# A change to a kernel

A Trainium2 kernel in raw Bass. Each change is traced through the code before it is run; then its result is given, and at the end why.

## The inputs

From the reference program:

~~~python
D_MODEL = 2048
BATCH = 1
SEQ = 256
DEPTH = 1
MIX_WIDTH = D_MODEL
ATTN_WIDTH = MIX_WIDTH // 2
SSM_WIDTH = MIX_WIDTH - ATTN_WIDTH
ATTN_HEAD_DIM = 128
ATTN_HEADS = ATTN_WIDTH // ATTN_HEAD_DIM
MOBA_BLOCK = 256
MOBA_TOPK = 3
Q_CHUNK = 32
SSM_HEAD_DIM = 64
SSM_HEADS = SSM_WIDTH // SSM_HEAD_DIM
SSM_GROUPS = 2
SSM_HEADS_PER_GROUP = SSM_HEADS // SSM_GROUPS
SSM_STATE = 128
SSM_CONV = 4
SSD_CHUNK = 128
XBC_WIDTH = SSM_WIDTH + 2 * SSM_GROUPS * SSM_STATE
IN_COLS = 3 * ATTN_WIDTH + SSM_WIDTH + XBC_WIDTH + SSM_HEADS
SPLIT_POINTS = (ATTN_WIDTH, 2 * ATTN_WIDTH, 3 * ATTN_WIDTH,
                3 * ATTN_WIDTH + SSM_WIDTH, 3 * ATTN_WIDTH + SSM_WIDTH + XBC_WIDTH)
D_FF = 5632
FFN_CONV = 3
EPS = 1e-6
ATTN_WIDTH_2 = D_MODEL // 2
HEAD_DIM_ATTN = 128
N_HEADS_ATTN = ATTN_WIDTH_2 // HEAD_DIM_ATTN
DILATION_PATTERNS = ((128, 1), (512, 4), (2048, 16))
RET_WIDTH = D_MODEL // 2
N_HEADS_RET = 4
RET_V_DIM = RET_WIDTH // N_HEADS_RET
RET_CHUNK = 128
def setup_inputs(seed=0):
    out = dict(first_inputs(seed))
    for name, value in second_inputs(seed + 1).items():
        if name != "x":
            out[name + "_2"] = value
    return out
def setup_inputs(seed=0):
    import zlib
    import numpy as np
    out = dict(_drawn_inputs(seed))
    spreads = {}
    factors = {'norm1_w': 2.876,
     'q_norm_w': 8.0,
     'k_norm_w': 8.0,
     'ssm_conv_b': 3.1,
     'ssm_norm_w': 4.646,
     'norm2_w': 4.511,
     'ffn_conv_b': 4.483,
     'norm_gain_2': 8.0,
     'b_ada_2': 4.977,
     'ret_decay_logit_f_2': 21.984,
     'final_gain_2': 23.03,
     'ret_decay_logit_b_2': 26.032}
    for name, (base, spread) in spreads.items():
        noise = np.random.default_rng([zlib.crc32(name.encode()), seed]).standard_normal(out[name].shape)
        drawn = base * np.exp(spread * noise) if base else spread * noise
        out[name] = __import__('jax').numpy.asarray(drawn.astype(out[name].dtype))
    for name, factor in factors.items():
        out[name] = (out[name] * factor).astype(out[name].dtype)
    return out
~~~

## The kernel

This version passes the check below. Parts that the changes do not touch are left out, as marked.

~~~python
from contextlib import ExitStack
import concourse.bass as bass
from concourse import mybir
F32 = mybir.dt.float32
F32R = mybir.dt.float32r
ALU = mybir.AluOpType
ACT = mybir.ActivationFunctionType
AX_X = mybir.AxisListType.X
P = 128
S = 256
D = 2048
DT = D // P
EPS = 1e-6
# ... lines 14 to 17 left out
FF_GROUPS = FF_TILES // 4
RET_HEADS = 4
RAW = 8
SPLIT = 4
LEAD = 4
B_IN, B_OUT, B_FF = 0, 11, 15
B_IN2 = B_FF + 3 * FF_GROUPS
B_OUT2 = B_IN2 + 14
BLOCKS = B_OUT2 + 4
G_IN, G_OUT, G_FF = 0, 11, 15
G_IN2 = G_FF + 6 * FF_GROUPS
G_OUT2 = G_IN2 + 14
# ... lines 30 to 35 left out
OUT_UNITS = ([(0, k) for k in range(6)] + [(1, k) for k in range(6)] + [(0, 6), (0, 7), (1, 6), (1, 7)]
             + [(2, k) for k in range(8)] + [(3, k) for k in range(8)])
# ... lines 38 to 49 left out
def build(nc, xT, weights, w_dt, w_ada, c_rows, params, const1, const2, outT):
    ctx = ExitStack()
    with ctx:
        at = [(nc.sbuf_base + 127) // 128 * 128]
# ... lines 54 to 62 left out
        def sem(name):
            return ctx.enter_context(nc.semaphore(name))
        X, _ = place("X", [P, DT, S])
        raw, _ = place("raw", [P, RAW, 1024])
        whi, _ = place("whi", [P, SPLIT, 1024], F32R)
        wlo, _ = place("wlo", [P, SPLIT, 1024], F32R)
        at[0] += 192
        gh, _ = place("gh", [P, DT, S], F32R)
        at[0] += 0
        gl, _ = place("gl", [P, DT, S], F32R)
# ... lines 73 to 75 left out
        rb, _ = place("rb", [P, S])
        small, _ = place("small", [P, 512])
        modT, _ = place("modT", [P, 48])
        ones, ident, tri, ident32 = cst[:, 0:P], cst[:, P:2 * P], cst[:, 2 * P:3 * P], cst[:, 3 * P:]
# ... lines 80 to 91 left out
        SQX1, _ = place("SQX1", [P, 2, 4, S], offset=area + 1024 * Q0)
# ... lines 93 to 101 left out
        SQY = [buf[:, :, :, :].rearrange("p a b s -> p (a b) s") for buf in (PTS1, SB1)]
# ... lines 103 to 107 left out
        ah, o = place("ah", [P, 4, S], F32R, offset=o)
        al, o = place("al", [P, 4, S], F32R, offset=o)
        SQX2, o = place("SQX2", [P, 2, 4, S], offset=o)
        ah2, o = place("ah2", [P, 4, S], F32R, offset=o)
        al2, o = place("al2", [P, 4, S], F32R, offset=o)
        TH, _ = place("TH", [P, 8, S], offset=area)
# ... lines 114 to 118 left out
        VS2, o = place("VS2", [P, 2, 2, P], offset=o)
        assert o <= nc.sbuf_usable_end, (o, nc.sbuf_usable_end)
        E12 = SB2
        SQR = c2[:, 2:4, :, :]
        SQX4, _ = place("SQX4", [P, 2, 4, S], offset=ada_at)
# ... lines 124 to 129 stand in the diff
        s_raw = [sem(f"s_raw{j}") for j in range(RAW)]
        s_hi = sem("s_hi")
        s_lo = sem("s_lo")
        s_used = sem("s_used")
        s_warm = sem("s_warm")
        s_evac = sem("s_evac")
        s_gh, s_gl = sem("s_gh"), sem("s_gl")
        s_mask, s_wdt, s_c2, s_out = sem("s_mask"), sem("s_wdt"), sem("s_c2"), sem("s_out")
        s_ready = sem("s_ready")
        s_sq, s_sum, s_ss, s_root, s_rb = (sem("s_sq"), sem("s_sum"), sem("s_ss"), sem("s_root"), sem("s_rb"))
        s_dve, s_act = sem("s_dve"), sem("s_act")
        s_base, s_tap, s_silu = sem("s_base"), sem("s_tap"), sem("s_silu")
        s_fbase, s_ftap, s_fsilu, s_prod, s_ah, s_al = (sem("s_fbase"), sem("s_ftap"), sem("s_fsilu"),
                                                       sem("s_prod"), sem("s_ah"), sem("s_al"))
        s_wdth, s_wdtl, s_dtp = sem("s_wdth"), sem("s_wdtl"), sem("s_dtp")
        s_sp, s_spe, s_spl, s_la = sem("s_sp"), sem("s_spe"), sem("s_spl"), sem("s_la")
        s_nsq, s_nr, s_nrt, s_qk = sem("s_nsq"), sem("s_nr"), sem("s_nrt"), sem("s_qk")
        s_vt, s_sc, s_pt, s_pv = sem("s_vt"), sem("s_sc"), sem("s_pt"), sem("s_pv")
        s_vs, s_exp, s_pts, s_ahi, s_alo = sem("s_vs"), sem("s_exp"), sem("s_pts"), sem("s_ahi"), sem("s_alo")
        s_sb, s_nm, s_pn, s_gated = sem("s_sb"), sem("s_nm"), sem("s_pn"), sem("s_gated")
        s_ac, s_at, s_nb, s_cb, s_cbm = sem("s_ac"), sem("s_at"), sem("s_nb"), sem("s_cb"), sem("s_cbm")
        s_xt, s_xd, s_z = sem("s_xt"), sem("s_xd"), sem("s_z")
        s_r, s_e, s_ex, s_m, s_y, s_yo = sem("s_r"), sem("s_e"), sem("s_ex"), sem("s_m"), sem("s_y"), sem("s_yo")
        s_ysq, s_ysum, s_yrt, s_yn = sem("s_ysq"), sem("s_ysum"), sem("s_yrt"), sem("s_yn")
        s_c, s_adaw = sem("s_c"), [sem("s_adaw0"), sem("s_adaw1")]
        s_ada, s_mt, s_crow = sem("s_ada"), sem("s_mt"), sem("s_crow")
        s_zs = sem("s_zs")
        s_dtr, s_dts, s_or = sem("s_dtr"), sem("s_dts"), sem("s_or")
        s_de, s_dm, s_rvt, s_rvs, s_rsc, s_rm, s_ro = (sem("s_de"), sem("s_dm"), sem("s_rvt"), sem("s_rvs"),
                                                      sem("s_rsc"), sem("s_rm"), sem("s_ro"))
# ... lines 160 to 165 stand in the diff
            for j in range(RAW):
                if j < len(X_PARTS):
                    part = slice(*X_PARTS[j])
                    sp.dma_start(X[:, part, :], xT[:, part, :]).then_inc(s_x[j], 16)
                sp.dma_start(raw[:, j, :], weights[j, :, :]).then_inc(s_raw[j], 16)
            with sp.Fori(1, BLOCKS) as i:
                for j in range(RAW):
# ... lines 173 to 180 stand in the diff
        def _(pool):
            pool.wait_ge(s_gh, DT)
            pool.dma_start(c_act[:, :], c_rows).then_inc(s_crow, 16)
            pool.wait_ge(s_evac, G_OUT + 2)
            for b in range(2):
                pool.dma_start(ada_w[:, b, :], w_ada[b, :, :]).then_inc(s_adaw[b], 16)
            with pool.Fori(1, ADA_TILES // 2) as i:
                for b in range(2):
# ... lines 189 to 194 stand in the diff
            def link(ins):
                links[0] += 1
                ins.then_inc(s_act, 1)
                act.wait_ge(s_act, links[0])
            def split(blk, j):
                blk, j = blk + j // RAW, j % RAW
                act.wait_ge(s_raw[j], blk * 16 + 16)
                act.wait_ge(s_used, blk * RAW + j + 1)
                act.activation(whi[:, j % SPLIT, :], raw[:, j, :], ACT.Copy).then_inc(s_hi, 1)
            def group(blk):
                for j in range(8):
# ... lines 206 to 222 stand in the diff
            act.dma_start(prm[:, :], params).then_inc(s_prm, 16)
            act.dma_start(cst[:, :], const1[:, 0:3 * P + 32]).then_inc(s_cst, 16)
            act.wait_ge(s_prm, 16)
            act.activation(small[:, 240:241], col("eps"), ACT.Copy).then_inc(s_warm, 1)
            for u in range(DT // 2):
# ... lines 228 to 230 left out
                for t in (2 * u, 2 * u + 1):
                    act.activation(gh[:, t, :], X[:, t, :], ACT.Copy, scale=col("norm1", t)).then_inc(s_gh, 1)
                if u < 4:
                    split(B_IN, u)
# ... lines 235 to 239 left out
            def ssm_base(g, t):
# ... lines 241 to 244 left out
                act.activation(conv_acc[:, t, :], U[:, 4 * g + t, 3:3 + S], ACT.Identity,
                               bias=col("ssm_conv", w), scale=col("ssm_conv", w + 4)).then_inc(s_base, 1)
# ... lines 247 to 260 left out
            def head_root(h):
# ... lines 262 to 264 left out
                act.activation(SB1[:, h % 2, :, :], PS[:, 6 + h % 2, :].rearrange("p (c d) -> p c d", c=2), ACT.Sqrt,
                               bias=col("eps"), scale=1.0 / P).then_inc(s_nrt, 1)
            def attention(step, h, layer):
                H = layer * HEADS + h
                SB, PTS, VS = (SB2, PTS2, VS2) if layer else (SB1, PTS1, VS1)
# ... lines 270 to 371 left out
            def ffn_base(i, val):
                src, dst = (UV, CV) if val else (UG, CG)
                for t in range(4):
                    k = (i * 4 + t + (FF_TILES if val else 0)) * 4 + AT["ffn_conv"]
                    act.activation(dst[:, t, :], src[:, t, 2:2 + S], ACT.Identity, bias=prm[:, bass.ds(k, 1)],
                                   scale=prm[:, bass.ds(k + 3, 1)]).then_inc(s_fbase, 1)
# ... lines 378 to 392 left out
            def ffn(i):
                blk = i * 3 + (B_FF - 1)
                grp = i * 6 + (G_FF - 4)
# ... lines 396 to 400 left out
                for j in range(4, 8):
                    split(blk, LEAD + j)
                split(blk + 1, LEAD)
                act.wait_ge(s_evac, grp + 3)
                ffn_base(i, False)
                for j in range(1, 8):
                    split(blk + 1, LEAD + j)
                split(blk + 2, LEAD)
                act.wait_ge(s_evac, grp + 4)
                ffn_base(i, True)
                for j in range(1, 8):
                    split(blk + 2, LEAD + j)
                    if i is last and j == 4:
                        ffn_silu(i)
                    if i is last and j == 7:
                        ffn_hi(i, ah2)
            last = FF_GROUPS - 1
            with act.Fori(1, last) as i:
# ... lines 419 to 433 stand in the diff
                    gate_silu(QB, ZA2 + 4 * (n - 16), G_IN2 + 2 + 2, s_zs)
                if n in (32, 33):
                    gate_silu(QB, ZR2 + 4 * (n - 32), G_IN2 + 4 + 2, s_zs)
                if n in (36, 38, 40, 42):
# ... lines 438 to 442 left out
                    for k in range(2):
                        act.activation(E12[:, k, :, :], c2[:, 2 + k, :, :], ACT.Exp,
                                       scale=small[:, 248 + 4 * k + r:249 + 4 * k + r]).then_inc(s_de, 1)
                for r in range(RET_HEADS):
                    step = n - (RET0 + 2 * r)
                    if step == 0:
# ... lines 449 to 451 left out
                        act.activation(PTS2[:, r % 2, :, :], PS[:, 4, :].rearrange("p (c d) -> p c d", c=2),
                                       ACT.Copy).then_inc(s_rvs, 1)
# ... lines 454 to 459 left out
                    if step == 5:
                        act.wait_ge(s_rsum, r + 1)
                        act.activation(VS2[:, r % 2, :, :], PS[:, 7, 0:S].rearrange("p (c d) -> p c d", c=2), ACT.Sqrt,
                                       bias=col("eps"), scale=1.0 / S).then_inc(s_rrt, 1)
                if 0 <= n - (IN2_SLOTS - 8) < 6:
                    act.wait_ge(s_ry, 2 * RET_HEADS)
                    act.wait_ge(s_gated, 4)
                    converted(n - (IN2_SLOTS - 8), QB, ZR2, ZA2)
# ... lines 468 to 474 stand in the diff
                    act.activation(QB[:, 4 * g:4 * g + 4, :], acc_tiles((G_IN2 + g) % 2), ACT.Copy).then_inc(s_evac, 1)
                slot2(n)
            for s in range(32):
                if s < 28:
                    split(B_OUT2, LEAD + s)
                slot2(IN2_SLOTS + s)
                if s in (13, 15, 23, 31):
                    c = (13, 15, 23, 31).index(s)
# ... lines 483 to 489 stand in the diff
            def link(ins):
                links[0] += 1
                ins.then_inc(s_dve, 1)
                dve.wait_ge(s_dve, links[0])
            def split(blk, j):
                blk, j = blk + j // RAW, j % RAW
                dve.wait_ge(s_hi, blk * RAW + j + 1)
                dve.tensor_tensor(wlo[:, j % SPLIT, :], raw[:, j, :], whi[:, j % SPLIT, :].bitcast(F32),
                                  ALU.subtract).then_inc(s_lo, 1)
            def group(blk):
                for j in range(8):
                    split(blk, LEAD + j)
            def finished(last, grp):
                dve.wait_ge(s_used, last + 1 + SPLIT)
                dve.wait_ge(s_evac, grp + 2)
            def add_to_x(last, grp, par, first):
                finished(last, grp)
                x = X[:, first:first + 4, :]
                dve.tensor_tensor(x, acc_tiles(par), x, ALU.add).then_inc(s_evac, 1)
            def scaled_lo(base, name, first, end):
                for t in range(first, end):
                    dve.wait_ge(s_gh, base + t + 1)
# ... lines 512 to 521 stand in the diff
            dve.sem_inc(s_evac, 2)
            dve.wait_ge(s_prm, 16)
            for u in range(DT // 2):
                for t in (2 * u, 2 * u + 1):
                    dve.wait_ge(s_gh, t + 1)
                    dve.scalar_tensor_tensor(gl[:, t, :], X[:, t, :], col("norm1", t), gh[:, t, :].bitcast(F32),
                                             ALU.mult, ALU.subtract).then_inc(s_gl, 1)
                if u < 4:
                    split(B_IN, u)
            dve.memset(U[:, :, 0:3], 0.0).then_inc(s_ready, 1)
            def ssm_evac(g):
                finished(8 * (B_IN + g) + 7, G_IN + g)
                dve.wait_ge(s_rb, 1)
                dve.tensor_tensor(U[:, 4 * g:4 * g + 4, 3:3 + S], acc_tiles((G_IN + g) % 2),
                                  rb[:, :].unsqueeze(1).to_broadcast([P, 4, S]), ALU.mult).then_inc(s_evac, 1)
# ... lines 537 to 640 left out
            def attention(step, h, layer):
                H = layer * HEADS + h
                SB = SB2 if layer else SB1
# ... lines 644 to 667 left out
                if step == 5 and layer:
                    dve.wait_ge(s_pv, H + 1)
                    z = QB[:, ZA2 + h, :]
                    dve.tensor_tensor(z, PS[:, 6, 0:S], z, ALU.mult).then_inc(s_gated, 1)
                    if h >= 4:
                        dve.wait_ge(s_gated, h + 1)
                        dve.wait_ge(s_ahi, H - 3)
                        dve.tensor_tensor(gl[:, 8 + h, :], z, gh[:, 8 + h, :].bitcast(F32), ALU.subtract).then_inc(s_gl, 1)
                if step == 5 and not layer and h >= 4:
                    dve.wait_ge(s_ahi, h + 1)
                    dve.tensor_tensor(gl[:, 8 + h, :], PS[:, 6, 0:S], gh[:, 8 + h, :].bitcast(F32),
                                      ALU.subtract).then_inc(s_gl, 1)
# ... lines 680 to 682 left out
                    if 0 <= step < 6:
                        attention(step, h, layer)
            def converted(k, before, buf, a, b):
                src = a + 2 * k if k < 4 else b + 2 * (k - 4)
                dve.wait_ge(s_gh, before + k + 1)
# ... lines 688 to 695 stand in the diff
                if n == 6:
                    inverse_root(0)
                    dve.wait_ge(s_rb, 1)
                    dve.wait_ge(s_ready, 1)
                g, j = n // 8 - 1, n % 8
# ... lines 701 to 749 left out
            def ffn_evac(last, grp, par, dst):
                finished(last, grp)
                dve.tensor_tensor(dst[:, :, 2:2 + S], acc_tiles(par), rb[:, :].unsqueeze(1).to_broadcast([P, 4, S]),
                                  ALU.mult).then_inc(s_evac, 1)
            def ffn_taps(i, val, t):
                src, dst = (UV, CV) if val else (UG, CG)
# ... lines 756 to 758 left out
                dve.scalar_tensor_tensor(dst[:, t, :], src[:, t, 1:1 + S], prm[:, bass.ds(k + 2, 1)], dst[:, t, :],
                                         ALU.mult, ALU.add).then_inc(s_ftap, 1)
                dve.wait_ge(s_ftap, i * 16 + (2 * (n + t) + 1))
                dve.scalar_tensor_tensor(dst[:, t, :], src[:, t, 0:S], prm[:, bass.ds(k + 1, 1)], dst[:, t, :],
                                         ALU.mult, ALU.add).then_inc(s_ftap, 1)
            def ffn_product(i):
                dve.wait_ge(s_fsilu, i + 1)
                dve.wait_ge(s_ftap, i * 16 + 16)
                dve.tensor_tensor(CG[:, :, :], CG[:, :, :], CV[:, :, :], ALU.mult).then_inc(s_prod, 1)
# ... lines 768 to 774 stand in the diff
            ffn_evac(8 * B_FF + 7, G_FF, G_FF % 2, UG)
            split(B_FF + 1, LEAD)
            for j in range(1, 8):
                split(B_FF + 1, LEAD + j)
                if 2 <= j < 6:
                    ffn_taps(0, False, j - 2)
            ffn_evac(8 * B_FF + 15, G_FF + 1, (G_FF + 1) % 2, UV)
            for t in range(4):
                ffn_taps(0, True, t)
            last = FF_GROUPS - 1
            def ada_tile(i, k):
                dve.wait_ge(s_adaw[k % 2], i * (16 * ADA_STEP // 2) + (16 * (k // 2 + 1) - 16 * ADA_STEP // 2))
                w = ada_w[:, k % 2, :]
                dve.scalar_tensor_tensor(w, w, 1.0, c_act[:, :], ALU.mult, ALU.mult,
                                         accum_out=modT[:, bass.ds(i * ADA_STEP + (k - ADA_STEP), 1)]).then_inc(s_ada, 1)
            def ffn(i, ada=False):
                blk = i * 3 + (B_FF - 1)
                unit = i * 24 + 8 * (B_FF - 1)
                grp = i * 6 + (G_FF - 4)
# ... lines 794 to 802 left out
                for j in range(8):
# ... lines 804 to 806 left out
                    if ada and j in (0, 6, 7):
                        ada_tile(i, 3 + (0, 6, 7).index(j))
                ffn_evac(unit + 15, grp + 1, (G_FF + 1) % 2, UV)
                for j in range(8):
                    split(blk + 2, LEAD + j)
                    if i is last and j == 7:
                        ffn_lo(i, ah2, al2)
                    if j % 2:
                        add_to_x(unit + (16 + j), grp + (2 + j // 2), (G_FF + j // 2) % 2, 4 * (j // 2))
                    if 2 <= j < 6:
                        ffn_taps(i, True, j - 2)
                    if i is last and j == 6:
                        ffn_product(i)
            dve.wait_ge(s_c, 1)
            with dve.Fori(1, 1 + ADA_TILES // ADA_STEP) as i:
                ffn(i, True)
            for i in range(1 + ADA_TILES // ADA_STEP, FF_GROUPS):
                ffn(i)
            dve.wait_ge(s_ada, ADA_TILES)
# ... lines 826 to 858 stand in the diff
                    dve.wait_ge(s_c2, 16)
                for k in range(2):
                    dve.tensor_tensor(E12[:, k, :, :], E12[:, k, :, :], c2[:, 4 + k, :, :], ALU.mult).then_inc(s_dve, 1)
                links[0] += 2
                dve.wait_ge(s_dve, links[0])
                dve.tensor_tensor(DM[:, r, :, :], E12[:, 0, :, :], E12[:, 1, :, :], ALU.add).then_inc(s_dm, 1)
            def decayed(r):
# ... lines 866 to 870 left out
                dve.scalar_tensor_tensor(SB2[:, r % 2, :, :], PS[:, 5, :].rearrange("p (c d) -> p c d", c=2),
                                         SCALE, DM[:, r, :, :], ALU.mult, ALU.mult).then_inc(s_rm, 1)
# ... lines 873 to 876 left out
            def gated(r):
# ... lines 878 to 882 left out
                dve.tensor_tensor(z, QB[:, VR2 + 2 * r:VR2 + 2 * r + 2, :], z, ALU.mult).then_inc(s_ry, 1)
                dve.wait_ge(s_ry, 2 * r + 1)
                dve.tensor_tensor(z, z, inv, ALU.mult).then_inc(s_ry, 1)
            def slot2(n):
# ... lines 887 to 893 left out
                        retained(r)
                    if step == 5:
                        gated(r)
                if 0 <= n - (IN2_SLOTS - 8) < 6:
                    converted(n - (IN2_SLOTS - 8), 3 * DT + 6, QB, ZR2, ZA2)
# ... lines 899 to 905 stand in the diff
                    split(B_OUT2, LEAD + s)
# ... lines 907 to 936 stand in the diff
                        mm = pe.matmul(out[:, t, :], wlo[:, b, w], hi[:, kt, :], start=False, stop=last and half == 1,
                                       skip_group_check=True)
                mm.then_inc(s_used, 1)
            def group(unit, j0, units, grp, par, hi, lo, need):
                pe.wait_ge(s_evac, grp + 1)
                for u in range(units):
                    pe.wait_ge(s_lo, unit + (u + 1))
# ... lines 944 to 949 stand in the diff
                g, u = n // 8, n % 8
# ... lines 951 to 975 stand in the diff
                SB, PTS, VS = (SB2, PTS2, VS2) if layer else (SB1, PTS1, VS1)
                if layer:
                    q, k, v = (QB[:, head_tile(*at_, h), :] for at_ in ((Q02, Q12), (K02, K12), (V02, V12)))
                else:
                    q, k, v = (QKVZ[:, head_tile(*at_, h), :] for at_ in ((Q0, Q1), (K0, K1), (V0, V1)))
                if step == 0:
                    if layer:
                        pe.wait_ge(s_evac, (G_IN2 + 10 if h < 4 else G_IN2 + 13) + 2)
# ... lines 984 to 987 left out
                    for c in range(2):
                        mm = pe.matmul(PS[:, 4, S * c:S * c + S], q[:, P * c:P * c + P], k, start=True, stop=True)
                    mm.then_inc(s_sc, 1)
                if step == 3:
# ... lines 992 to 999 left out
                    for c in range(2):
                        mm = pe.transpose(PS[:, 7, P * c:P * c + P], v[:, P * c:P * c + P], ident)
# ... lines 1002 to 1005 left out
                    for c in range(2):
                        for b in range(2):
                            mm = pe.transpose(PS[:, 5, S * b + P * c:S * b + P * c + P], SB[:, h % 2, c, P * b:P * b + P],
                                              ident)
                    mm.then_inc(s_pt, 1)
                if step == 5:
# ... lines 1012 to 1019 left out
                    for b in range(2):
                        mm = pe.matmul(PS[:, 6, 0:S], VS[:, h % 2, b, :], PTS[:, h % 2, b, :],
# ... lines 1022 to 1028 left out
            def slot1(n):
# ... lines 1030 to 1032 left out
                if n == 9:
                    pe.wait_ge(s_wdtl, 1)
                    for kt in range(DT):
# ... lines 1036 to 1038 left out
                        mm = pe.matmul(PS[:, 5, 0:S], wdt_l[:, w], gh[:, kt, :], start=False, stop=(kt == DT - 1))
# ... lines 1040 to 1047 left out
                if n == 19:
# ... lines 1049 to 1052 left out
                    for c in range(2):
                        mm = pe.matmul(PS[0:16, 7, S + P * c:S + P * c + P], LA[:, c, :], tri, start=True, stop=True)
                    mm.then_inc(s_ac, 1)
                if 24 <= n < 32:
# ... lines 1057 to 1060 left out
                    for c in range(2):
                        mm = pe.transpose(PS[:, 4 + j % 2, P * c:P * c + P], U[:, j, 3 + P * c:3 + P * c + P], ident)
# ... lines 1063 to 1079 left out
                if 37 <= n < 37 + SSM_HEADS:
                    q = n - 37
                    lo, bank = 64 * (q % 2), 6 + q // 2 % 2
# ... lines 1083 to 1089 left out
                if n in (55, 56):
                    g = n - 55
                    pe.wait_ge(s_ysq, g + 1)
                    for t in range(4):
                        mm = pe.matmul(PS[:, 6 + g, 0:S], ones, SQY[g][:, t, :], start=(t == 0), stop=(t == 3))
                    mm.then_inc(s_ysum, 1)
                for b, h0 in ((60, 0), (82, 4)):
                    h, odd = divmod(n - b, 2)
                    if not odd and 0 <= h < 4:
# ... lines 1099 to 1106 left out
                        pe.matmul(PS[:, 6 + h % 2, :], ones, PTS1[:, h % 2, :, :], start=True, stop=True).then_inc(s_nr, 1)
# ... lines 1108 to 1110 left out
            LA = small[:, 88:120].rearrange("p (c h) -> p c h", c=2)
            for n in range(IN_SLOTS):
                stream_in(B_IN, G_IN, n, lambda kt: kt + 1)
                slot1(n)
            for s in range(32):
                stream_out(B_OUT, G_OUT, s, DT)
                slot1(IN_SLOTS + s)
            need_ff = lambda kt: DT + 10 + kt + 1
            whole(B_FF, G_FF, G_FF % 2, need_ff)
            sum_squares(1, SQX2)
# ... lines 1121 to 1134 stand in the diff
                    if step == 0:
                        pe.wait_ge(s_evac, G_IN2 + 8 + 2)
                        if r:
                            pe.wait_ge(s_rvs, r)
                            pe.wait_ge(s_rm, r)
                        for c in range(2):
                            for e in range(2):
                                mm = pe.transpose(PS[:, 4, S * c + P * e:S * c + P * e + P],
                                                  QB[:, VR2 + 2 * r + e, P * c:P * c + P], ident)
                        mm.then_inc(s_rvt, 1)
                        for c in range(2):
                            mm = pe.matmul(PS[:, 5, S * c:S * c + S], QB[:, KR2 + r, P * c:P * c + P], QB[:, QR2 + r, :],
                                           start=True, stop=True)
                        mm.then_inc(s_rsc, 1)
                    if step == 2:
# ... lines 1150 to 1153 left out
                        for e in range(2):
                            for c in range(2):
                                mm = pe.matmul(PS[:, 6, S * e:S * e + S], PTS2[:, r % 2, c, P * e:P * e + P],
                                               SB2[:, r % 2, c, :], start=(c == 0), stop=(c == 1))
                        mm.then_inc(s_ro, 1)
                    if step == 5:
# ... lines 1160 to 1162 left out
                        for e in range(2):
                            mm = pe.matmul(PS[:, 7, 0:S], ones, SQR[:, r % 2, e, :], start=(e == 0), stop=(e == 1))
                        mm.then_inc(s_rsum, 1)
                attention_slot(n, ATT2, 0, 1)
                attention_slot(n, ATT3, 4, 1)
            before = 2 * DT + 10
# ... lines 1169 to 1178 stand in the diff
def _out_units(w):
    u = _units(w)
    return [u[g, OUT_TILES[2 * k] // 2][None] for g, k in OUT_UNITS]
def _cols(v):
    return v.reshape(-1, P).T
def kernel(**inputs):
# ... lines 1185 to 1211 left out
    table = dict(norm1=_cols(a["norm1_w"][0]), norm2=_cols(a["norm2_w"][0]), ssm_norm=_cols(a["ssm_norm_w"][0]),
                 q_norm=_cols(a["q_norm_w"][0]), k_norm=_cols(a["k_norm_w"][0]), gain2=_cols(a["norm_gain_2"][0]),
                 final=_cols(a["final_gain_2"]), b_ada=_cols(a["b_ada_2"][0]),
# ... lines 1215 to 1217 left out
                 eps=np.full((P, 1), EPS, f))
# ... lines 1219 to 1241 left out
~~~

## The check

Each version is built for the chip and then run in the instruction-level simulator with its race detector on. The run must end, and the outputs must be finite and agree with the reference within bounds. A version can fail by a data race, a semaphore race, a deadlock, NaN or inf, wrong values, a read of memory that it has not written, or a refusal by the build. The simulator fills memory that was never written with NaN and refuses most reads of bytes that still belong to an earlier tile. The race detector takes semaphore waits and drains, with what follows from them, as order. Queue order serves between TensorE's matmuls and transposes, except in the row-tile case below; on another engine it does not order a compute instruction's write after an earlier compute instruction's read, whatever the distance. It also counts as data races, when nothing orders them, two engines on one PSUM bank and 32-partition quadrant, reads included; two matmuls from different row tiles of one tiling mode into one bank and quadrant; and two Pool instructions in which different Q7 cores both read or both write the same 16 partitions, the cores being counted from each operand's start partition. A wait on an engine's compute instruction covers its earlier compute instructions. Most reads of SBUF or PSUM bytes last written under another tensor's name are refused, padding included.

## Change 1, to the kernel above

~~~diff
--- before.py
+++ after.py
@@ -124,6 +124,13 @@
         PS = ctx.enter_context(nc.psum_tensor("PS", [P, 8, 512], F32))
         def col(name, i=0, n=1):
             return prm[:, AT[name] + i:AT[name] + i + n]
+        own = PS[:, 4:8, 0:S]
+        rcol = small[:, 228:232].rearrange("p (k c) -> p k c", k=2)
+        SQUARES, SUMS = (0, 4, 8, 15), (0, 3, 6, 8)
+        late_par = ((G_IN2 - 1) % 2, (G_OUT2 + 3) % 2)
+        TURNS = (3, 5, 7, 9, 11, 13, 15)
+        def spread(k):
+            return PS[:, 2 * late_par[k - 2] + 1, 0:S]
         def acc_tiles(par):
             return PS[:, 2 * par:2 * par + 2, :].rearrange("p b (t s) -> p (b t) s", t=2)
         s_prm, s_cst, s_x = sem("s_prm"), sem("s_cst"), [sem(f"s_x{c}") for c in range(len(X_PARTS))]
@@ -160,6 +167,9 @@
         s_rsq, s_rsum, s_rrt, s_ry, s_rhi = sem("s_rsq"), sem("s_rsum"), sem("s_rrt"), sem("s_ry"), sem("s_rhi")
         s_h, s_fin = sem("s_h"), sem("s_fin")
         s_tile, s_part = sem("s_tile"), sem("s_part")
+        s_fold, s_own, s_near, s_far = sem("s_fold"), sem("s_own"), sem("s_near"), sem("s_far")
+        s_rcol, s_icol, s_spread, s_gain = sem("s_rcol"), sem("s_icol"), sem("s_spread"), sem("s_gain")
+        s_copy, s_pool = sem("s_copy"), sem("s_pool")
         block = ctx.enter_context(nc.Block())
         @block.sync
         def _(sp):
@@ -173,8 +183,8 @@
                     sp.wait_ge(s_lo, i * RAW + (j + 1 - RAW))
                     sp.dma_start(raw[:, j, :], weights[bass.ds(i * RAW + j, 1), :, :].rearrange("a p n -> (a p) n")
                                  ).then_inc(s_raw[j], 16)
-            for q in range(4):
-                sp.wait_ge(s_fin, 4 * q + 4)
+            for q, signal, count in ((1, s_fin, 1), (2, s_fin, 2), (0, s_pool, 1), (3, s_fin, 4)):
+                sp.wait_ge(signal, count)
                 sp.dma_start(outT[:, 4 * q:4 * q + 4, :], X[:, 4 * q:4 * q + 4, :]).then_inc(s_out, 16)
             sp.wait_ge(s_out, 64)
         @block.gpsimd
@@ -189,6 +199,10 @@
                     pool.wait_ge(s_ada, i * 2 + (b - 1))
                     pool.dma_start(ada_w[:, b, :], w_ada[bass.ds(i * 2 + b, 1), :, :].rearrange("a p n -> (a p) n")
                                    ).then_inc(s_adaw[b], 16)
+            pool.wait_ge(s_gain, 4)
+            pool.wait_ge(s_copy, 1)
+            x = X[:, 0:4, :]
+            pool.tensor_tensor(x, x, rb[:, :].unsqueeze(1).to_broadcast([P, 4, S]), ALU.mult).then_inc(s_pool, 1)
         @block.scalar
         def _(act):
             links = [0]
@@ -206,17 +220,27 @@
                     split(blk, LEAD + j)
             def squares(k, c, buf):
                 if c >= 2:
-                    act.wait_ge(s_sum, 2 * k + c - 1)
-                if c < 3:
+                    act.wait_ge(s_sum, SUMS[k] + c - 1)
+                if c < 3 or k < 2:
                     act.activation(buf[:, (c > 0) * 1, :, :], X[:, 4 * c:4 * c + 4, :], ACT.Square).then_inc(s_sq, 1)
                     return
                 for t in range(4):
-                    if k >= 2:
-                        act.wait_ge(s_tile, 4 * (k - 2) + t + 1)
+                    act.wait_ge(s_tile, 4 * (k - 2) + t + 1)
                     act.activation(buf[:, 1, t, :], X[:, 12 + t, :], ACT.Square).then_inc(s_sq, 1)
+                    if t == 0:
+                        act.activation(small[:, 241:242], col("eps"), ACT.Sqrt).then_inc(s_warm, 1)
+                    if k == 3 and t < 3:
+                        gained(12 + t, SQUARES[k] + 4 + t)
+            def gained(t, squared):
+                act.wait_ge(s_sq, squared)
+                act.activation(X[:, t, :], X[:, t, :], ACT.Copy, scale=col("final", t)).then_inc(s_gain, 1)
             def root(k, n):
                 act.wait_ge(s_ss, k + 1)
                 act.activation(rb[:, :], PS[:, 4, 0:S], ACT.Sqrt, bias=col("eps"), scale=1.0 / n).then_inc(s_root, 1)
+            def column_root(k):
+                act.wait_ge(s_ss, k + 1)
+                act.activation(rcol[:, k - 2, :], PS[:, 2 * late_par[k - 2], 0:2], ACT.Sqrt, bias=col("eps"),
+                               scale=1.0 / D).then_inc(s_rcol, 1)
             def scaled_hi(name, first, end):
                 for t in range(first, end):
                     act.activation(gh[:, t, :], X[:, t, :], ACT.Copy, scale=col(name, t)).then_inc(s_gh, 1)
@@ -419,15 +443,17 @@
                 ffn(i)
             ffn(last)
             for d in range(4):
-                split(B_IN2 - 1, LEAD + 2 * d)
-                split(B_IN2 - 1, LEAD + 2 * d + 1)
                 if d < 3:
+                    split(B_IN2 - 1, LEAD + 2 * d)
+                    split(B_IN2 - 1, LEAD + 2 * d + 1)
                     act.wait_ge(s_evac, G_IN2 - 4 + d + 3)
                 squares(2, d, SQX2)
-            root(2, D)
+            column_root(2)
             for t in range(DT):
                 act.wait_ge(s_h, t + 1)
                 act.activation(gh[:, t, :], TH[:, t % 8, :], ACT.Identity, bias=modT[:, t:t + 1]).then_inc(s_gh, 1)
+                if t in TURNS:
+                    split(B_IN2 - 1, LEAD + 6 + TURNS.index(t))
             act.dma_start(c2[:, :, :, :], const2).then_inc(s_c2, 16)
             def slot2(n):
                 if n in (16, 17):
@@ -468,7 +494,8 @@
                 attention_slot(n, ATT2, 0, 1)
                 attention_slot(n, ATT3, 4, 1)
             for n in range(IN2_SLOTS):
-                split(B_IN2, LEAD + n)
+                if n >= len(TURNS) - 2:
+                    split(B_IN2, LEAD + n)
                 if n % 8 == 7:
                     g = n // 8
                     act.wait_ge(s_used, 8 * B_IN2 + n + 1 + SPLIT)
@@ -483,7 +510,12 @@
                     if c < 3:
                         act.wait_ge(s_evac, G_OUT2 + c + 3)
                     squares(3, c, SQX4)
-            root(3, D)
+                    if c < 3:
+                        for t in range(4 * c, 4 * c + 4):
+                            gained(t, SQUARES[3] + c + 1)
+            column_root(3)
+            act.wait_ge(s_spread, 3)
+            act.activation(rb[:, :], own[:, 0, :], ACT.Copy).then_inc(s_copy, 1)
         @block.vector
         def _(dve):
             links = [0]
@@ -512,10 +544,22 @@
                     dve.scalar_tensor_tensor(gl[:, t, :], X[:, t, :], col(name, t), gh[:, t, :].bitcast(F32),
                                              ALU.mult, ALU.subtract).then_inc(s_gl, 1)
             def sum_chunk(k, c, buf):
-                dve.wait_ge(s_sq, 7 * k + c + 1)
+                dve.wait_ge(s_sq, SQUARES[k] + c + 1)
                 if c > 1:
-                    dve.wait_ge(s_sum, 2 * k + c - 1)
+                    dve.wait_ge(s_sum, SUMS[k] + c - 1)
                 dve.tensor_tensor(buf[:, 0, :, :], buf[:, 0, :, :], buf[:, 1, :, :], ALU.add).then_inc(s_sum, 1)
+            def fold(k, c, buf):
+                dve.wait_ge(s_sum, SUMS[k] + c)
+                link(dve.tensor_tensor(buf[:, 0, 0:2, :], buf[:, 0, 0:2, :], buf[:, 0, 2:4, :], ALU.add))
+                dve.tensor_tensor(buf[:, 0, 0, :], buf[:, 0, 0, :], buf[:, 0, 1, :], ALU.add).then_inc(s_fold, 1)
+            def near(k, t, buf):
+                dve.wait_ge(s_sq, SQUARES[k] + 4 + t)
+                dve.wait_ge(s_near if t else s_fold, 2 * (k - 2) + 1 if t else k + 1)
+                dve.tensor_tensor(buf[:, 0, 0, :], buf[:, 0, 0, :], buf[:, 1, t, :], ALU.add).then_inc(s_near, 1)
+            def column_inverse(k):
+                dve.wait_ge(s_rcol, k - 1)
+                dve.reciprocal(rcol[:, k - 2, :], rcol[:, k - 2, :]).then_inc(s_icol, 1)
+                dve.wait_ge(s_spread, k - 1)
             def inverse_root(k):
                 dve.wait_ge(s_root, k + 1)
                 dve.reciprocal(rb[:, :], rb[:, :]).then_inc(s_rb, 1)
@@ -688,8 +732,10 @@
                 dve.tensor_tensor(gl[:, 2 * k:2 * k + 2, :], buf[:, src:src + 2, :], gh[:, 2 * k:2 * k + 2, :].bitcast(F32),
                                   ALU.subtract).then_inc(s_gl, 1)
             def slot1(n):
-                if 1 <= n < 3:
+                if 1 <= n < 4:
                     sum_chunk(0, n, SQX1)
+                if n == 3:
+                    fold(0, 3, SQX1)
                 if n == 5:
                     dve.wait_ge(s_wdth, 1)
                     dve.tensor_tensor(wdt_l[:, :], wdt_f[:, :], wdt_h[:, :].bitcast(F32), ALU.subtract).then_inc(s_wdtl, 1)
@@ -768,7 +814,11 @@
             def ffn_lo(i, hi=ah, lo=al):
                 dve.wait_ge(s_ah, i + 1)
                 dve.tensor_tensor(lo[:, :, :], CG[:, :, :], hi[:, :, :].bitcast(F32), ALU.subtract).then_inc(s_al, 1)
-            group(B_FF)
+            for j in range(8):
+                split(B_FF, LEAD + j)
+                if j == 1:
+                    sum_chunk(1, 3, SQX2)
+                    fold(1, 3, SQX2)
             inverse_root(1)
             dve.wait_ge(s_rb, 2)
             dve.wait_ge(s_ready, 3)
@@ -826,33 +876,38 @@
             link(dve.tensor_tensor(modT[:, :], modT[:, :], col("b_ada", 0, 48), ALU.add))
             dve.scalar_tensor_tensor(modT[:, 16:32], modT[:, 16:32], 1.0, col("gain2", 0, 16), ALU.add, ALU.mult
                                      ).then_inc(s_mt, 1)
-            for d in range(4):
+            for d in range(3):
                 split(B_IN2 - 1, LEAD + 2 * d)
                 split(B_IN2 - 1, LEAD + 2 * d + 1)
-                if d < 3:
-                    add_to_x(8 * (B_IN2 - 1) + 2 * d + 1, G_IN2 - 4 + d, (G_IN2 - 4 + d) % 2, 4 * d)
-                if 0 < d < 3:
+                add_to_x(8 * (B_IN2 - 1) + 2 * d + 1, G_IN2 - 4 + d, (G_IN2 - 4 + d) % 2, 4 * d)
+                if d:
                     sum_chunk(2, d, SQX2)
-            finished(8 * B_IN2 - 1, G_IN2 - 1)
+            fold(2, 2, SQX2)
             for t in range(4):
-                dve.tensor_tensor(X[:, 12 + t, :], acc_tiles((G_IN2 - 1) % 2)[:, t, :], X[:, 12 + t, :], ALU.add
-                                  ).then_inc(s_tile, 1)
+                if t < 3:
+                    dve.wait_ge(s_own, t + 1)
+                else:
+                    finished(8 * B_IN2 - 1, G_IN2 - 1)
+                dve.tensor_tensor(X[:, 12 + t, :], own[:, t, :], X[:, 12 + t, :], ALU.add).then_inc(s_tile, 1)
+                if t in (1, 2):
+                    near(2, t - 1, SQX2)
             dve.wait_ge(s_tile, 4)
             dve.sem_inc(s_evac, 1)
-            inverse_root(2)
             dve.wait_ge(s_mt, 1)
-            dve.wait_ge(s_rb, 3)
+            column_inverse(2)
             for t in range(DT + 1):
                 if t < DT:
                     if t >= 8:
                         dve.wait_ge(s_gl, 2 * DT + 10 + t - 7)
-                    dve.scalar_tensor_tensor(TH[:, t % 8, :], X[:, t, :], modT[:, 16 + t:17 + t], rb[:, :],
+                    dve.scalar_tensor_tensor(TH[:, t % 8, :], X[:, t, :], modT[:, 16 + t:17 + t], spread(2),
                                              ALU.mult, ALU.mult).then_inc(s_h, 1)
                 if t:
                     k = t - 1
                     dve.wait_ge(s_gh, 2 * DT + 6 + k + 1)
                     dve.scalar_tensor_tensor(gl[:, k, :], TH[:, k % 8, :], modT[:, k:k + 1], gh[:, k, :].bitcast(F32),
                                              ALU.add, ALU.subtract).then_inc(s_gl, 1)
+                    if k in TURNS:
+                        split(B_IN2 - 1, LEAD + 6 + TURNS.index(k))
             def decays(r):
                 dve.wait_ge(s_de, 2 * r + 2)
                 if r == 0:
@@ -899,7 +954,8 @@
                 attention_slot(n, ATT2, 0, 1)
                 attention_slot(n, ATT3, 4, 1)
             for n in range(IN2_SLOTS):
-                split(B_IN2, LEAD + n)
+                if n >= len(TURNS) - 2:
+                    split(B_IN2, LEAD + n)
                 slot2(n)
             for s in range(32):
                 if s < 28:
@@ -907,30 +963,45 @@
                 slot2(IN2_SLOTS + s)
                 if s in (13, 15, 23, 31):
                     c = (13, 15, 23, 31).index(s)
-                    finished(8 * B_OUT2 + s, G_OUT2 + c)
+                    if c == 3:
+                        fold(3, 2, SQX4)
+                    else:
+                        finished(8 * B_OUT2 + s, G_OUT2 + c)
                     for t in range(4):
                         k = 4 * c + t
-                        ins = dve.scalar_tensor_tensor(X[:, k, :], acc_tiles((G_OUT2 + c) % 2)[:, t, :],
-                                                       modT[:, 32 + k:33 + k], X[:, k, :], ALU.mult, ALU.add)
-                        ins.then_inc(s_tile if c == 3 else s_part, 1)
+                        acc = acc_tiles((G_OUT2 + c) % 2)
+                        if c == 3:
+                            acc = own
+                            if t < 3:
+                                dve.wait_ge(s_own, 3 + t + 1)
+                            else:
+                                finished(8 * B_OUT2 + s, G_OUT2 + c)
+                        dve.scalar_tensor_tensor(X[:, k, :], acc[:, t, :], modT[:, 32 + k:33 + k], X[:, k, :], ALU.mult,
+                                                 ALU.add).then_inc(s_tile if c == 3 else s_part, 1)
+                        if c == 3 and t in (1, 2):
+                            near(3, t - 1, SQX4)
                     if c < 3:
                         dve.wait_ge(s_part, 4 * c + 4)
                         dve.sem_inc(s_evac, 1)
                     if 0 < c < 3:
                         sum_chunk(3, c, SQX4)
-            inverse_root(3)
-            dve.wait_ge(s_rb, 4)
-            for t in range(DT):
-                dve.scalar_tensor_tensor(X[:, t, :], X[:, t, :], col("final", t), rb[:, :], ALU.mult, ALU.mult
-                                         ).then_inc(s_fin, 1)
+            column_inverse(3)
+            dve.wait_ge(s_gain, 15)
+            for first, tiles in ((4, 4), (8, 4), (12, 3)):
+                x = X[:, first:first + tiles, :]
+                dve.tensor_tensor(x, x, spread(3).unsqueeze(1).to_broadcast([P, tiles, S]), ALU.mult).then_inc(s_fin, 1)
+            dve.scalar_tensor_tensor(X[:, 15, :], X[:, 15, :], col("final", 15), spread(3), ALU.mult, ALU.mult
+                                     ).then_inc(s_fin, 1)
         @block.tensor
         def _(pe):
-            def product(b, out, tiles, first, last, hi, lo):
+            def product(b, out, tiles, first, last, hi, lo, apart=False, ready=None):
                 for half in range(2):
                     kt = tiles[half]
+                    if ready is not None:
+                        pe.wait_ge(s_gl, ready(kt))
                     for t in range(4):
                         w = slice(512 * half + P * t, 512 * half + P * t + P)
-                        pe.matmul(out[:, t, :], whi[:, b, w], hi[:, kt, :], start=first and half == 0 and t % 2 == 0,
+                        pe.matmul(out[:, t, :], whi[:, b, w], hi[:, kt, :], start=first and half == 0 and (apart or t % 2 == 0),
                                   stop=False, skip_group_check=True)
                         pe.matmul(out[:, t, :], whi[:, b, w], lo[:, kt, :], start=False, stop=False,
                                   skip_group_check=True)
@@ -944,6 +1015,40 @@
                     if need is not None:
                         pe.wait_ge(s_gl, need(2 * u + 1))
                     product((j0 + u) % SPLIT, acc_tiles(par), (2 * u, 2 * u + 1), u == 0, u == units - 1, hi, lo)
+            def last_pair(b, kts, first, unit, hi, lo):
+                for t in range(4):
+                    for u in range(2):
+                        if t == 0:
+                            pe.wait_ge(s_lo, unit + u + 1)
+                        for half in range(2):
+                            kt = kts[2 * u + half]
+                            w = slice(512 * half + P * t, 512 * half + P * t + P)
+                            pe.matmul(own[:, t, :], whi[:, b + u, w], hi[:, kt, :], start=first and u == 0 and half == 0,
+                                      stop=False, skip_group_check=True)
+                            pe.matmul(own[:, t, :], whi[:, b + u, w], lo[:, kt, :], start=False, stop=False,
+                                      skip_group_check=True)
+                            mm = pe.matmul(own[:, t, :], wlo[:, b + u, w], hi[:, kt, :], start=False,
+                                           stop=(u == 1 and half == 1), skip_group_check=True)
+                        if t == 3:
+                            mm.then_inc(s_used, 1)
+                    if t < 3:
+                        mm.then_inc(s_own, 1)
+            def column_squares(k, buf):
+                at = PS[:, 2 * late_par[k - 2], 0:2]
+                pe.wait_ge(s_near, 2 * (k - 1))
+                for n, src in enumerate((buf[:, 0, 0, :], buf[:, 1, 2, :], buf[:, 1, 3, :])):
+                    if n:
+                        pe.wait_ge(s_sq, SQUARES[k] + 5 + n)
+                    for c in range(2):
+                        mm = pe.matmul(at[:, c:c + 1], src[:, P * c:P * c + P], ones[:, 0:1], start=(n == 0 and c == 0),
+                                       stop=(n == 2), skip_group_check=True)
+                mm.then_inc(s_ss, 1)
+                pe.wait_ge(s_icol, k - 1)
+                for out in (spread(k), own[:, 0, :])[0:k - 1]:
+                    for c in range(2):
+                        mm = pe.matmul(out[:, P * c:P * c + P], rcol[:, k - 2, c:c + 1].to_broadcast([P, P]), ident,
+                                       start=(c == 0), stop=(c == 1), skip_group_check=True)
+                    mm.then_inc(s_spread, 1)
             def whole(blk, grp, par, need):
                 group(blk * 8, 0, 8, grp, par, gh, gl, need)
             def stream_in(blk, grp, n, need):
@@ -951,25 +1056,21 @@
                 if u == 0:
                     pe.wait_ge(s_evac, grp + g + 1)
                 pe.wait_ge(s_lo, 8 * blk + n + 1)
-                pe.wait_ge(s_gl, need(2 * u + 1))
-                product(n % SPLIT, acc_tiles((grp + g) % 2), (2 * u, 2 * u + 1), u == 0, u == 7, gh, gl)
-            def stream_out(blk, grp, s, base):
+                product(n % SPLIT, acc_tiles((grp + g) % 2), (2 * u, 2 * u + 1), u == 0, u == 7, gh, gl,
+                        ready=need if g == 0 else None)
+            def stream_out(blk, grp, s, base, last=False):
                 g, u = OUT_UNITS[s]
                 if u == 0:
                     pe.wait_ge(s_evac, grp + g + 1)
                 pe.wait_ge(s_lo, 8 * blk + s + 1)
                 pe.wait_ge(s_gl, base + (1 + u if u < 6 else 2 * u - 4))
-                product(s % SPLIT, acc_tiles((grp + g) % 2), (2 * u, 2 * u + 1), u == 0, u == 7, gh, gl)
+                product(s % SPLIT, own if last else acc_tiles((grp + g) % 2), (2 * u, 2 * u + 1), u == 0,
+                        u == 7 and not last, gh, gl, apart=last)
             def sum_squares(k, buf):
-                pe.wait_ge(s_sum, 2 * k + 2)
+                pe.wait_ge(s_fold, k + 1)
                 if k:
                     pe.wait_ge(s_root, k)
-                for t in range(4):
-                    pe.matmul(PS[:, 4, 0:S], ones, buf[:, 0, t, :], start=(t == 0), stop=False)
-                for t in range(4):
-                    pe.wait_ge(s_sq, 7 * k + 4 + t)
-                    mm = pe.matmul(PS[:, 4, 0:S], ones, buf[:, 1, t, :], start=False, stop=(t == 3))
-                mm.then_inc(s_ss, 1)
+                pe.matmul(PS[:, 4, 0:S], ones, buf[:, 0, 0, :], start=True, stop=True).then_inc(s_ss, 1)
             pe.sem_inc(s_used, SPLIT)
             def attention(step, h, layer):
                 H = layer * HEADS + h
@@ -1121,14 +1222,15 @@
             whole(B_FF + 1, G_FF + 1, (G_FF + 1) % 2, need_ff)
             def down(i, unit, grp, hi=ah, lo=al):
                 pe.wait_ge(s_al, i + 1)
-                for d in range(4):
+                for d in range(4 if hi is ah else 3):
                     group(unit + 2 * d, 2 * d, 2, grp + d, (G_FF + d) % 2, hi, lo, None)
             with pe.Fori(1, FF_GROUPS) as i:
                 whole(i * 3 + (B_FF - 1), i * 6 + (G_FF - 4), G_FF % 2, need_ff)
                 whole(i * 3 + B_FF, i * 6 + (G_FF - 3), (G_FF + 1) % 2, need_ff)
                 down(i - 1, i * 24 + 8 * (B_FF + 1), i * 6 + (G_FF - 2))
             down(FF_GROUPS - 1, 8 * (B_IN2 - 1), G_IN2 - 4, ah2, al2)
-            sum_squares(2, SQX2)
+            last_pair(2, range(4), True, 8 * B_IN2 - 2, ah2, al2)
+            column_squares(2, SQX2)
             def slot2(n):
                 for r in range(RET_HEADS):
                     step = n - (RET0 + 2 * r)
@@ -1169,10 +1271,11 @@
             for n in range(IN2_SLOTS):
                 stream_in(B_IN2, G_IN2, n, lambda kt: before + kt + 1)
                 slot2(n)
-            for s in range(32):
-                stream_out(B_OUT2, G_OUT2, s, before + DT)
+            for s in range(30):
+                stream_out(B_OUT2, G_OUT2, s, before + DT, last=OUT_UNITS[s][0] == 3)
                 slot2(IN2_SLOTS + s)
-            sum_squares(3, SQX4)
+            last_pair(2, range(12, 16), False, 8 * B_OUT2 + 30, gh, gl)
+            column_squares(3, SQX4)
 def _units(w):
     k, n = w.shape
     return w.reshape(k // 256, 2, P, n // 512, 512).transpose(3, 0, 2, 1, 4).reshape(n // 512, k // 256, P, 1024)
~~~

### Trace

1. Hunks in order.
 - PSUM and helper names: `own` is banks 4 to 7, columns 0:256; `rcol` is `small` 228:232; `SQUARES`, `SUMS`, `late_par`, `TURNS` and `spread` are added.
 - Ten new semaphores.
 - SP stores in the order q = 1, 2, 0, 3 on `s_fin` or `s_pool`.
 - Pool scales X tiles 0 to 3 by `rb`.
 - ACT: `squares` recounted, a warm Sqrt into `small` 241, `gained`, `column_root`.
 - ACT: splits moved into the TH loop, IN2 splits start at n = 5, and `rb` is copied from `own[:, 0]`.
 - DVE: `fold`, `near`, `column_inverse`, a third sum chunk for k = 0 and 1, `own` reads, `spread` reads, a new final scale.
 - PE: `apart`, `ready`, `last_pair`, `column_squares`, a one-matmul `sum_squares`, three `down` groups, 30 output slots.

2. Constants. `D_FF` 5632 gives 44 tiles, so `FF_GROUPS` = 11, `G_IN2` = 15+66 = 81 and `G_OUT2` = 95. `late_par` = (80%2, 98%2) = (0, 0). Column sums therefore go to bank 0, and `spread` is bank 1 for both k.

3. `s_sq` counts. k = 0 and 1 give four increments each; k = 2 and 3 give 3+4 = 7. Starts are 0, 4, 8, 15, as `SQUARES` says. `s_sum` gives 3, 3, 2, 2, with starts 0, 3, 6, 8, as `SUMS` says. `fold` waits at `SUMS[k] + c` = 3, 6, 8, 10, the full count each time. `near(k, t)` waits for `SQUARES[k]+4+t`, the square of tile 12+t. `s_near` reaches 2 and then 4, and `column_squares` waits for 2*(k-1). All agree.

4. Is every square summed once? `buf[:,0]` holds chunks 0 to 2, folded to `[0,0]`. `near` adds `[1,0]` and `[1,1]`; PE adds `[1,2]` behind `s_sq` +6 and `[1,3]` behind +7. ACT writes `buf[:,1,t]` for chunk 3 only after `SUMS[k]+2`, when the chunk 2 add has read the buffer. Inside `fold` the dependent add stands behind `link`. The sum is complete.

5. Does early `sum_squares(0)` deadlock? It now needs DVE slot 3 (`sum_chunk(0,3)`, `fold`). That slot's split of unit 7 needs unit 3 used. The PE call and ACT's `squares(0,3)` stand in left-out lines. A PE call at slot 3 or later, and before DVE slot 6 needs `inverse_root(0)`, is served, since ACT can run ahead to unit 7 with DVE's lo parts through unit 7. A call at slot 2 would hang; nothing printed shows one. For k = 1, PE calls it after `whole(B_FF)`. DVE adds chunk 3 at j = 1 with lo parts through unit 5 ready, so ACT is not held before its squares unless they stand very late in left-out lines.

6. `last_pair` in the FFN. Units 8*B_IN2-2 and -1 sit in slots 2 and 3, as `b=2` gives. Their splits are LEAD+2 and LEAD+3 of that block, done at d = 1. Each unit increments `s_used` once at t = 3, so the total is kept. Each `own[:, t]` starts in its own bank with `first and u == 0 and half == 0`. DVE reads bank 4 at `s_own` 1 while PE writes bank 5; tile 3 waits on `finished`, whose `s_evac` 82 equals 2+80 groups. The banks never coincide.

7. Group 80 no longer writes banks 0 and 1. Their last user is group 78 (d = 1), read by `add_to_x`. PE writes bank 0 behind `s_near` 2, later on DVE's queue than that read and tied to it, since a wait on an engine's compute instruction covers its earlier compute instructions. The first matmul clears the bank's bits; column 1 then finds its bit clear and overwrites, as the Trainium skill's PSUM page states. The later sources accumulate in both columns.

8. `matmul(at[:, c:c+1], src[:, 128c:...], ones[:, 0:1])` gives out[s] = the sum over partitions. ACT takes the root into `rcol`, DVE inverts it, and PE waits for `s_icol`. Broadcast `rcol` times `ident` gives out[m, n] = rcol[n]. Two halves fill 256 columns; the second half, without start, falls on cleared bits. Layout and values are right. `stop` on only the second half has no effect on chip data per that page. Any other users of `small` 228:232 would be in left-out lines; the printed ones (88:120, 240, 241, 248 up) miss it.

9. Does PE overwrite `spread(2)` while DVE reads it? DVE raises `s_evac` to 83 before the TH loop, so that wait alone does not protect bank 1. Group 81 has parity 1, banks 2 and 3. Group 82 takes banks 0 and 1 at n = 8. Before it, unit 7 of group 81 waited for `before + 16` on `s_gl`; that increment comes at loop t = 16, after the last `spread(2)` read at t = 15. This closes it.

10. `ready=need if g == 0 else None`: `before` = 42 = 16+10+16. Each half waits for its own kt; by the end of g = 0 all sixteen are waited for, so later groups hold.

11. TURNS splits. Index 0 to 6 is B_IN2 units 2 to 8, and n = 5 continues with unit 9. ACT at t = 7 (unit 4) needs unit 0 used, hence gl 0 and 1, already issued by DVE. At t = 9, 11, 13, 15 it needs units 1, 2, 3, 4 used, the last needing kt 9 and the lo of unit 4 from k = 7. DVE's split at k follows its h write of k+1, which ACT's split at t = k does not need. No cycle. Slot reuse stays behind `s_used`.

12. Output tail. Group 3 runs in `own` at s = 24 to 29, then units 30 and 31. Are banks 4 to 7 still in attention use? `(0, 7)` at s = 13 needs `base + 10`, the last head's gl, which follows its bank 6 read and so its scores, transposes and product. The six `converted` results cover retention. Attention is over before s = 24. `last_pair(2, range(12, 16), False, ...)` continues with kt 12 to 15 and gives `s_own` 4 to 6, matching `3 + t + 1`.

13. `gained`. ACT waits for its own square (`s_sq` 16, 17, 18, then 19+t) before the in-place write. X writes are ordered before it by `s_evac` or `s_tile`. The count is 12+3 = 15; tile 15 takes its gain in the last DVE instruction. That instruction writes X[:, 15] behind `s_spread`, which PE raised after `s_sq` 22, so ACT's read has ended. The warm Sqrt writes only `small` 241, twice, with waits through DVE and PE between.

14. Final copy. For k = 3, `s_spread` gives 2 for bank 1 and 3 for bank 4. PE writes bank 4 behind `s_icol` 2, after DVE's read of `own[:, 0]`. ACT reads bank 4 while DVE reads bank 1. Pool has no PSUM operand, only X and `rb`, behind `s_gain` 4 and `s_copy` 1. DVE never touches tiles 0 to 3 then. SP stores each quarter behind `s_fin` 1, 2, `s_pool` 1 and `s_fin` 4; `s_out` reaches 64.

15. Weighing. No printed line gives a fault. The riskiest new access is DVE's long read of bank 1 beside the early start of the second input projection; it is closed by `pe.wait_ge(s_gl, ready(kt))` over all of group 81. What remains is the unseen slot of `sum_squares(0)` and the unseen use of `small`. The forecast is that the version passes.

Verdict before the run: it passes the check (chance of passing: 83 in 100).

### Result

The version passed the check. It also gave the right result on a Trainium2 chip.

## Why change 1 passed

A near version failed with a data race:

~~~text
PsumBankConflict: PSUM bank conflict (core 0): DVE READ(PS) and the earlier Activation READ(PS) both use PSUM bank 1, partitions 0-31, and nothing orders them: the earlier instruction is Activation instruction #921 and engine DVE is only synchronized with Activation instructions through #920.
Prior Instruction I-2093 : ACT Activation wait:S[s_spread]>=2 out=[dt.float32@rb_57_set:[[256, 128], [1, 256]]] in=[dt.float32@PS_set+512:[[4096, 128], [1, 256]], 0, 1, 0] func=ActivationFunctionType.Copy  update:S[s_copy]++1
[cut]
~~~

From that version to this one:

~~~diff
--- before.py
+++ after.py
@@ -515,6 +515,6 @@
                             gained(t, SQUARES[3] + c + 1)
             column_root(3)
-            act.wait_ge(s_spread, 2)
-            act.activation(rb[:, :], spread(3), ACT.Copy).then_inc(s_copy, 1)
+            act.wait_ge(s_spread, 3)
+            act.activation(rb[:, :], own[:, 0, :], ACT.Copy).then_inc(s_copy, 1)
         @block.vector
         def _(dve):
@@ -1045,8 +1045,9 @@
                 mm.then_inc(s_ss, 1)
                 pe.wait_ge(s_icol, k - 1)
-                for c in range(2):
-                    mm = pe.matmul(spread(k)[:, P * c:P * c + P], rcol[:, k - 2, c:c + 1].to_broadcast([P, P]), ident,
-                                   start=(c == 0), stop=(c == 1), skip_group_check=True)
-                mm.then_inc(s_spread, 1)
+                for out in (spread(k), own[:, 0, :])[0:k - 1]:
+                    for c in range(2):
+                        mm = pe.matmul(out[:, P * c:P * c + P], rcol[:, k - 2, c:c + 1].to_broadcast([P, P]), ident,
+                                       start=(c == 0), stop=(c == 1), skip_group_check=True)
+                    mm.then_inc(s_spread, 1)
             def whole(blk, grp, par, need):
                 group(blk * 8, 0, 8, grp, par, gh, gl, need)
~~~

The weak place is the tail. After the last `column_inverse(3)`, DVE reads the spread inverse root for tiles 4 to 15 through `spread(3)`, which is PSUM bank 1. ACT must at the same time copy that root to `rb`, because Pool cannot read PSUM.

In the near version ACT copied from `spread(3)` too, behind `act.wait_ge(s_spread, 2)`. The message shows exactly this: the copy waits for `S[s_spread]>=2`, reads `PS_set+512` and updates `s_copy`, and a DVE read of the same bank 1, partitions 0-31, is ordered only through Activation #920, not #921. The message does not name the DVE instruction; likely it is the first final scale. Two reads change nothing in memory, yet they count as a conflict. The message states that rule, and the Trainium skill's PSUM page agrees, counting reads against reads as a collision.

Here PE makes a second product in `own[:, 0, :]`, bank 4, through `for out in (spread(k), own[:, 0, :])[0:k - 1]:`. Counts are 1 for k = 2, then 2 (bank 1) and 3 (bank 4). ACT waits for 3 and reads bank 4 while DVE reads bank 1. DVE's earlier read of bank 4 is over, since PE writes it behind `s_icol` 2.

The trace in hindsight. Step 14 decided it: it recounted `s_spread` as 2 and 3 and put ACT on bank 4 and DVE on bank 1, the separation that the near version lacks. Step 15 ranked the bank 1 reads of k = 2 as riskiest instead, though its closing wait holds. Step 5 rested on the left-out slots of `sum_squares(0)` and `squares(0, 3)`, and step 8 on left-out users of `small`; the pass settles both for the simulator, and the right result on the chip adds a run there.

To carry over. When a change lets two engines take the same PSUM result at once, check that their reads fall in different banks or quadrants or are ordered by a wait, because two reads of one bank and quadrant already count as a conflict.
